# Four-layer transformer trunk: mixed attention, squared-ReLU feed-forward, final norm

A Trainium2 kernel in Tile, and a series of changes to it. Each change is traced through the code, then its result is given.

The kernel runs four layers on 256 tokens, each an attention mixer followed by an up and a down projection with a squared ReLU, and closes with a normalised output. The fp32 operands of the projections are split into a high and a low F32R part, and TensorE accumulates three products in PSUM; in the last layer part of the down projection uses Strassen sums of the activations. Weights come by DMA into four `raw` slots, ScalarE writes the high part and VectorE the low part, and GpSimd takes small powers and clears. Apart from the set-up of constants, work is first recorded as tasks with costs and `after` edges; `Plan` then computes start times and `run` issues the tasks in that order. PSUM banks, weight slots, query tiles and some others pass between tasks by `take` and `give`, while the remaining shared tags rely on the `after` edges and on the planned order.

## The inputs

The reference program's inputs, by name, type and shape:

~~~text
x: float32 [1, 256, 1024]
positions: int32 [1, 256]
attn_norm_g: float32 [4, 1024]
mlp_norm_g: float32 [4, 1024]
diff_w_in: float32 [2, 1024, 3072]
diff_w_out: float32 [2, 1024, 1024]
diff_lam_q1: float32 [2, 64]
diff_lam_k1: float32 [2, 64]
diff_lam_q2: float32 [2, 64]
diff_lam_k2: float32 [2, 64]
diff_subln_g: float32 [2, 128]
moba_w_in: float32 [1, 1024, 3072]
moba_w_out: float32 [1, 1024, 1024]
swa_w_in: float32 [1, 1024, 1280]
swa_b_in: float32 [1, 1280]
swa_sinks: float32 [1, 16]
swa_w_out: float32 [1, 1024, 1024]
mlp_w_up: float32 [4, 1024, 4096]
mlp_w_down: float32 [4, 4096, 1024]
final_norm_g: float32 [1024]
~~~

## The kernel

This version passes the check below. Parts that the changes do not touch are left out, as marked.

~~~python
import math
from contextlib import ExitStack
import numpy as np
import concourse.bass as bass
import concourse.tile as tile
from concourse import bass_isa, mybir
from concourse._compat import with_exitstack
from concourse.masks import make_identity
F32 = mybir.dt.float32
F32R = mybir.dt.float32r
I32 = mybir.dt.int32
AF = mybir.ActivationFunctionType
OP = mybir.AluOpType
AX = mybir.AxisListType
P = 128
D = 1024
S = 256
NT = S // P
DEPTH = 4
FF = 4096
HD = 64
EPS = 1e-6
THETA = 500000.0
NEG = -1.0e38
WARM = 8
RAW = 4
SPLIT = 3
TRIES = 8
SOON = 4.5
SHORT = 0.6
LESS = 2.0
WAY = 0.6
MARGIN = 56
OWN = 0.08
MOVE = (1.82, 1.95)
LATE = 4.0
ASIDE = ((0, 2), (0, 1, 2, 3, 4, 5), ())
EARLIER = {702: 0.7, 2508: 7.4, 2574: -1.3, 2675: -2.1, 4095: -0.9,
           4105: -5.225, 4107: -23.3, 4167: -3.1, 4176: 4, 4179: -7.9, 4180: 10.7, 4196: -23.9, 4270: 0.9, 4296: -7.5,
           4306: -5.2, 4309: -1.1, 4443: -7.1, 6437: -126, 6439: -126}
def f(ap):
    return ap.bitcast(F32)
class Task:
    def __init__(self, engine, cost, do, after, lag, rank, take, order, name):
        self.lag, self.rank, self.order, self.name, self.ways = lag, rank, order, name, {engine: (cost, do)}
        self.after, self.take, self.gives, self.done = [x for x in after if x is not None], take or {}, [], 0.0
def after(x, engine):
    return x.lag if x.engine != engine else OWN if engine in ("DVE", "ACT") else 0.0
class Plan:
    def __init__(self, room):
        self.tasks, self.room, self.now, self.named = [], room, None, 0
    def add(self, engine, cost, do, after=(), lag=None, rank=1, take=None, named=True):
        lag = {"PE": 0.2, "POOL": 0.08}.get(engine, 0.13) if lag is None else lag
        t = Task(engine, cost, do, after, lag, rank, take, len(self.tasks), self.named if named else None)
        self.tasks.append(t)
        self.named += named
        return t
    def give(self, name, tasks, holder, i=0):
        back = [name, holder, i, len(tasks)]
        for t in tasks:
            t.gives.append(back)
    def forth(self, key):
        tokens = {k: [(0.0, x) for x in ids] for k, ids in self.room.items()}
        waits, ready, free, given = [len(t.after) for t in self.tasks], {}, {}, {}
        self.progress = 0.0
        def open_(t):
# ... lines 67 to 73 left out
        for _ in self.tasks:
# ... lines 75 to 112 left out
            for x in t.before:
                waits[x.order] -= 1
                if not waits[x.order]:
                    open_(x)
        return max(free.values())
    def back(self, last):
        waits, ready, free, held = [len(t.before) for t in self.tasks], {}, {}, [0.0] * len(self.tasks)
        for t in self.tasks:
            if not t.before:
                ready.setdefault(t.engine, []).append(t)
        for _ in self.tasks:
# ... lines 124 to 133 left out
            for x in t.after:
                held[x.order] = max(held[x.order], free[t.engine] + after(x, t.engine))
                waits[x.order] -= 1
                if not waits[x.order]:
                    ready.setdefault(x.engine, []).append(x)
    def first_key(self, t):
# ... lines 140 to 142 left out
    def run(self):
        for t in self.tasks:
            t.before, t.due = [], t.done - next(iter(t.ways.values()))[0] if t.done else math.inf
        for t in self.tasks:
            for x in t.after:
                x.before.append(t)
        for t in reversed(self.tasks):
            for x in t.after:
                x.due = min(x.due, t.due - next(iter(x.ways.values()))[0] - x.lag)
        last, found = self.forth(self.first_key), []
        for _ in range(TRIES):
            self.back(last)
            last = self.forth(lambda t: (t.rank == 2, t.late))
            found.append((last, [t.late for t in self.tasks]))
        for t, late in zip(self.tasks, min(found, key=lambda x: x[0])[1]):
            t.late = late + EARLIER.get(t.name, 0.0)
        found.append((self.forth(lambda t: (t.rank == 2, t.late)),))
        for self.now in sorted(self.tasks, key=lambda t: t.start):
            self.now.ways[self.now.engine][1]()
class Ordered:
    def __init__(self, tc, engine):
        self.tc, self.engine = tc, engine
    def __getattr__(self, name):
# ... lines 166 to 170 left out
def trunk(ctx: ExitStack, tc: tile.TileContext, xT, gains, lams, swa_row, fng, weights, out):
    nc = tc.nc
    V, A, G, T = (Ordered(tc, x) for x in (nc.vector, nc.scalar, nc.gpsimd, nc.tensor))
    cst = ctx.enter_context(tc.tile_pool(name="cst", bufs=1))
    tiny = ctx.enter_context(tc.tile_pool(name="tiny", bufs=2))
    sb = ctx.enter_context(tc.tile_pool(name="sb", bufs=2))
    ps = ctx.enter_context(tc.tile_pool(name="ps", bufs=4, space=bass.MemoryType.PSUM))
    def bank(name, i=0):
        j = plan.now.got["wk"][i] if plan.now else 0
        return ps.tile([P, 512], F32, tag=f"wk{j}", name=name, bufs=1)
    def two_banks(name):
        return ps.tile([P, 2, 512], F32, tag="acc", name=name, bufs=2)
    def room(j, shape, name, dt=F32):
        return sb.tile(shape, dt, tag=f"slot{j}", name=name, bufs=1)
    def r3(n):
        return lambda t: t.rearrange("p (a b) -> p a b", a=n)
# ... lines 187 to 189 left out
    def act(n, do, after=(), more=0.0, **kw):
        return add("ACT", 0.105 + 0.00083 * n + more, do, after, **kw)
    def dve(n, do, after=(), more=0.0, **kw):
        return add("DVE", 0.072 + 0.00104 * n + more, do, after, **kw)
    PSUM, SCALED, SUMMED = -0.04, 0.09, 0.19
# ... lines 195 to 200 left out
    def on_dve(o, x, scale):
        V.tensor_scalar(o, x, scale, None, op0=OP.mult)
    def pe(cost, do, after=(), rank=1, **kw):
        return add("PE", cost, do, after, rank=rank, **kw)
    main = [None, 0.0]
    def product(cost, do, after, take=None, named=True):
        main[0] = t = pe(cost, do, [*after, main[0]], 2, take=take, named=named)
        main[1] += cost
        t.done = main[1]
        return t
    def matmul(o, lhsT, rhs, start, stop):
        T.matmul(o, lhsT, rhs, start=start, stop=stop, skip_group_check=True)
    def transpose(o, x):
        T.transpose(o, x, ident)
    def mm3(o, lh, ll, rh, rl, start, stop):
        matmul(o, lh, rh, start, False)
        matmul(o, lh, rl, False, False)
        matmul(o, ll, rh, False, stop)
    class Piece:
        def __init__(self, i, parts=1, loads=None, cuts=(0, 1024, 2048), split=True):
            self.i, self.hi, self.lo = i, [], []
            self.cuts, self.tiles = cuts, {}
            load = loads or []
            for h in range(len(load), parts):
                load.append(add("DMA", 3.2 / parts, lambda h=h: self.load(h, parts), load[-1:], lag=2.0,
                                take={"raw": 1} if h == 0 else None, named=h == 0))
            self.got = [load[(hi - 1) * parts // 2048] for hi in cuts[1:]]
            self.loaded = load[0]
            if split:
                self.split(self.got)
                give("raw", self.lo[-1:], load[0])
        def split(self, got):
            self.hi, self.lo = [], []
            for h, (lo, hi) in enumerate(zip(self.cuts, self.cuts[1:])):
                a = act(hi - lo, lambda h=h: self.high(h), [got[h], *self.hi[-1:]], take={"w": 1} if h == 0 else None, rank=3)
                b = dve(hi - lo, lambda h=h: self.low(h), [a], rank=3)
                self.hi.append(a)
                self.lo.append(b)
        def load(self, h, parts):
            if h == 0:
                j = plan.now.got["raw"][0]
                self.tiles["raw"] = sb.tile([P, 2048], F32, tag=f"raw{j}", name=f"raw{self.i}", bufs=1)
            s = slice(2048 * h // parts, 2048 * (h + 1) // parts)
            nc.sync.dma_start(self.tiles["raw"][:, s], weights[self.i, :, s])
        def high(self, h):
            if h == 0:
                j = plan.now.got["w"][0]
                for t in ("whi", "wlo"):
                    self.tiles[t] = sb.tile([P, 2048], F32R, tag=f"{t}{j}", name=f"{t}{self.i}", bufs=1)
            s = slice(*self.cuts[h:h + 2])
            A.activation(self.tiles["whi"][:, s], self.tiles["raw"][:, s], AF.Copy)
        def low(self, h):
            s = slice(*self.cuts[h:h + 2])
            V.tensor_tensor(self.tiles["wlo"][:, s], self.tiles["raw"][:, s], f(self.tiles["whi"][:, s]), op=OP.subtract)
        def at(self, w, n, k):
            return r3(n)(self.tiles[("whi", "wlo")[w]])[:, k]
        def ready(self, w, n, k):
            last = (k + 1) * 2048 // n
            return (self.hi, self.lo)[w][sum(c < last for c in self.cuts[1:])]
    class Form(Piece):
        def __init__(self, of, got, number):
            self.i, self.cuts, self.tiles, self.of = number, of.cuts, {}, of
            self.split(got)
        def high(self, h):
            self.tiles["raw"] = self.of.tiles["raw"]
            super().high(h)
    def less(o, x, y, after):
# ... lines 268 to 272 left out
    def piece(**kw):
        pieces.append(Piece(len(pieces), **kw))
        return pieces[-1]
    def release(x):
        give("w", [main[0]], x.hi[0])
    hT = [cst.tile([P, 512], F32, name=f"hT{j}") for j in range(4)]
    xv = xT.rearrange("(b p) t -> p b t", p=P)
    gn = cst.tile([P, 2 * DEPTH * 8 + 2 + NT], F32, name="gn")
# ... lines 281 to 292 left out
    first_act = cst.tile([P, 1], F32, name="first_act")
# ... lines 294 to 296 left out
    ones = cst.tile([P, P], F32, name="ones")
    V.memset(ones, 1.0)
    minus_half = cst.tile([P, 2 * NT], F32, name="minus_half")
# ... lines 300 to 304 left out
    invt = cst.tile([P, NT, 8], F32, name="invt")
    for j in range(8):
        G.memset(invt[:, :, j:j + 1], float(inv[j]))
    ident = cst.tile([P, P], F32, name="ident")
    make_identity(nc, ident)
    causal = cst.tile([P, 3, P], F32, name="causal")
    band = cst.tile([P, 3, P], F32, name="band")
# ... lines 312 to 320 left out
    cc = cst.tile([P, NT, 16], F32, name="cc")
    sn = cst.tile([P, NT, 8], F32, name="sn")
    nsn = cst.tile([P, NT, 8], F32, name="nsn")
    nlam = cst.tile([P, 2 + MARGIN], F32, name="nlam")[:, :2]
    def rotary_tables():
# ... lines 326 to 330 left out
        posf = cst.tile([P, NT], F32, name="posf")
        small(lambda: G.tensor_copy(posf, posi))
        an = cst.tile([P, NT, 8], F32, name="an")
        lo = cst.tile([P, NT, 8], F32, name="an_lo")
        small(lambda: G.tensor_tensor(an, invt, posf[:, :, None].to_broadcast([P, NT, 8]), op=OP.mult))
        small(lambda: G.memset(lo, 0.0))
        q = cst.tile([P, NT, 8], F32, name="turns")
        part = cst.tile([P, NT, 8], F32, name="turns_part")
# ... lines 339 to 362 left out
        ab = cst.tile([P, NT, 8], F32, name="ab")
# ... lines 364 to 372 left out
    def lambdas(after):
        lam_init = [0.8 - 0.6 * math.exp(-0.3 * i) for i in (0, 3)]
        st = {}
        def load():
            st["lv"] = sb.tile([P, 4, 2, HD], F32, tag="y", name="lv")
            nc.sync.dma_start(st["lv"], bcast(lams, 8 * HD))
        def first():
            lp = st["lp"] = sb.tile([P, 2, 2, HD], F32, tag="ropea", name="lp", bufs=1)
            st["ls"] = cst.tile([P, 2, 2], F32, name="ls")
            V.tensor_tensor(lp, st["lv"][:, 0::2], st["lv"][:, 1::2], op=OP.mult)
            V.tensor_reduce(st["ls"], lp, axis=AX.X, op=OP.add)
        def last():
            V.tensor_tensor(nlam, st["ls"][:, 1], st["ls"][:, 0], op=OP.subtract)
            for s in range(2):
                V.tensor_scalar(nlam[:, s:s + 1], nlam[:, s:s + 1], -lam_init[s], None, op0=OP.add)
                V.tensor_scalar(sg[:, s:s + 1], sg[:, s:s + 1], 1.0 - lam_init[s], None, op0=OP.mult)
        a = add("DMA", 0.8, load, [after], lag=6.5)
        a = dve(512, first, [a], 0.2, rank=4)
        a = act(4, lambda: A.activation(st["ls"], st["ls"], AF.Exp), [a], 1.2, rank=4)
        return dve(0, last, [a], 0.4, rank=4)
    def rsqrt(y, x, n):
        t = tiny.tile([P, n], F32, tag="nw", name="nw", bufs=6)
        V.tensor_scalar(y.bitcast(I32), x.bitcast(I32), -0.5, 1597463007.0, op0=OP.mult, op1=OP.add)
        for _ in range(3):
            V.tensor_tensor(t, y, y, op=OP.mult)
            V.scalar_tensor_tensor(t, t, -0.5, x, op0=OP.mult, op1=OP.mult)
            V.scalar_tensor_tensor(y, t, 1.5, y, op0=OP.add, op1=OP.mult)
    norms = iter(range(100))
    class Normed:
        def __init__(self, gain):
            self.gain, self.both, self.acc = gain, [None] * 4, None
            self.x, self.r = (cst.tile([P, NT], F32, name=f"{x}{next(norms)}") for x in ("nx", "nr"))
            self.hi, self.lo, self.last = [None] * 8, [None] * 8, None
        def part(self, d, after, on_vector=False):
            j, b = d // 2, d % 2
            def high():
                if self.both[j] is None:
                    self.both[j] = sb.tile([P, 2, 2, S], F32R, tag=f"hg{j}", name=f"hg{j}", bufs=1)
                A.activation(self.both[j][:, b, 0], hT[j][:, S * b:S * b + S], AF.Copy, scale=self.gain[:, d:d + 1])
            def low():
                V.scalar_tensor_tensor(self.both[j][:, b, 1], hT[j][:, S * b:S * b + S], self.gain[:, d:d + 1],
                                       f(self.both[j][:, b, 0]), op0=OP.mult, op1=OP.subtract)
            def other_high():
                self.both[j] = sb.tile([P, 2, 2, S], F32R, tag=f"hg{j}", name=f"hg{j}", bufs=1)
# ... lines 417 to 422 left out
        def sum(self, j, after, rank=1):
            st = {}
            def square():
                if j == 0:
                    self.acc = sb.tile([P, 512], F32, tag="acc2", name="acc2", bufs=1)
                else:
                    st["sq"] = sb.tile([P, 512], F32, tag="sq", name="sq")
# ... lines 430 to 440 left out
        def row(self, rank=1):
            def do():
                self.s = sb.tile([P, S], F32, tag="rows", name="rows", bufs=1)
# ... lines 444 to 446 left out
        def column(self, rank=1):
            x = self.x
            def do():
                s = self.s.rearrange("p (t m) -> p t m", t=NT)
                V.tensor_tensor(s, s, ident[:, None, :].to_broadcast([P, NT, P]), op=OP.mult)
                V.tensor_reduce(x, s, axis=AX.X, op=OP.add)
                V.tensor_scalar(x, x, 1.0 / D, EPS, op0=OP.mult, op1=OP.add)
            return x, dve(512, do, [self.row(rank)], 0.48, rank=rank)
        def column_by_products(self):
            x = self.x
            st = {}
            def do():
                st["p"] = bank("p_sum")
                for t in range(NT):
                    matmul(st["p"][:, P * t:P * t + P], self.acc[:, P * t:P * t + P], ones, True, True)
            def done():
                V.tensor_scalar(x, st["p"][:, :S].rearrange("p (t m) -> p t m", m=P)[:, :, 0], 1.0 / D, EPS,
                                op0=OP.mult, op1=OP.add)
            a = pe(0.45, do, [self.last], take={"wk": 1})
            z = dve(2, done, [a], 0.08)
            give("wk", [z], a)
            return x, z
        def factor(self, by_products):
            x, a = self.column_by_products() if by_products else self.column()
            if by_products:
                return add("POOL", 0.8, lambda: G.tensor_tensor(self.r, x, minus_half[:, :NT], op=OP.pow), [a])
            return dve(0, lambda: rsqrt(self.r, x, NT), [a], 1.8)
    PRODUCTS = ((0, 0), (1, 0), (0, 1))
    STEPS = (0.2267, 0.12)
    def proj(n, width):
        st, last = {}, []
        count = width // 256
        per = 8 // count
        for x in range(count):
            w = piece()
            last += projected(n, w, st, range(per * x, per * x + per), width)
            release(w)
        return (lambda t: st["p"][:, t, :width]), last[-NT:], last[0]
    def projected(n, w, st, ks, width=512, order=PRODUCTS):
        per, done = 2048 // width, []
        for at, (t, k, a, b) in enumerate((t, k, a, b) for k in ks for a, b in order for t in range(NT)):
            def do(t=t, k=k, a=a, b=b):
                if not st:
                    st["p"] = two_banks("p_in")
                matmul(st["p"][:, t, :width], n.both[k // 2][:, k % 2, a, P * t:P * t + P], w.at(b, per, k % per),
                       k + a + b == 0, k == 7 and (a, b) == order[-1])
            done.append(product(STEPS[width < 512], do, [(n.hi, n.lo)[a][k], w.ready(b, per, k % per)],
                                {"acc": 1} if k + at == 0 else None))
# ... lines 495 to 497 left out
        def load(y, h, parts, last):
            return add("DMA", 3.4 / parts, lambda: made[y].load(h, parts), last, lag=2.0, take={"raw": 1} if h == 0 else None)
# ... lines 500 to 524 left out
    def rope(x, nsub):
        ta = sb.tile([P, NT, nsub, 16], F32, tag="ropea", name="ropea", bufs=1)
        tb = sb.tile([P, NT, nsub, 16], F32, tag="ropeb", name="ropeb", bufs=1)
# ... lines 528 to 535 left out
    COLS = (slice(1, 1 + P), slice(1 + P, 1 + 3 * P))
    def scores(q, k, both, mask, sinks, sums_of, after, begin=None):
# ... lines 538 to 552 left out
        for c in range(2):
            for t, n in ((0, P), (1, S)):
                def least(c=c, t=t, n=n):
# ... lines 556 to 559 left out
                    if t == 0:
                        st["ns", c] = sb.tile([P, 7 * 64], F32, tag="ns", name="ns", bufs=2)
                        st["nm", c] = tiny.tile([P, NT], F32, tag="nm", name="nm", bufs=4)
# ... lines 563 to 590 left out
    class Keys:
        def __init__(self, both, after):
            self.tiles, self.both = [], both
            def clear():
                for x in range(2):
                    self.tiles.append(room(10 + x, [P, 2, 2, S], ("kpad", "kboth")[x], F32R))
                for t in self.tiles[:2 - both]:
                    for h, s in enumerate(HALVES):
                        G.memset(f(t[s, :, 1 - h, :]), 0.0)
            self.clear = add("POOL", 2.2 - 1.1 * both, clear, after)
    HALVES = [slice(HD * h, HD * h + HD) for h in range(2)]
# ... lines 602 to 614 left out
    class Queries:
        def __init__(self, both, src, after):
            p, a = turn(src, 2, after)
            def high():
                j = plan.now.got["q"][0]
                self.high = sb.tile([P, 2, S], F32R, tag=f"u{j - 2}", name="qh", bufs=1)
                self.both = room(j, [P, 2, 2, S], "qhl", F32R)
                A.activation(self.high, p(), AF.Copy, scale=0.125)
            def low():
                if not both:
                    V.scalar_tensor_tensor(self.both[:, 0], p(), 0.125, f(self.high), op0=OP.mult, op1=OP.subtract)
                    return
                for h, s in enumerate(HALVES):
                    V.scalar_tensor_tensor(self.both[s, :, h], p()[s], 0.125, f(self.high[s]), op0=OP.mult, op1=OP.subtract)
            def beside(copy):
                for h, s in enumerate(HALVES):
                    copy(self.both[HALVES[1 - h], :, h], f(self.high[s]))
            self.hi = act(512, high, [a], PSUM, take={"q": 1})
            lo = dve(1024 if both else 512, low, [self.hi], 0.29 * both)
            give("wk", [lo], a)
            self.ready = [lo, copied(512, beside, [self.hi])] if both else [lo]
            self.of = lambda b: lambda: (self.high[:, b], self.both[:, b] if both else self.both[:, 0, b])
    def put_keys(keys, src, n, after):
        p, a = turn(src, n, [keys.clear, *after])
        def high():
            for h, s in enumerate(HALVES):
                A.activation(keys.tiles[0][s, :n, h, :], p()[s], AF.Copy)
        def low():
            for h, s in enumerate(HALVES):
                o = keys.tiles[1][HALVES[1 - h] if keys.both else s, :n, h, :]
                V.tensor_tensor(o, p()[s], f(keys.tiles[0][s, :n, h, :]), op=OP.subtract)
# ... lines 646 to 652 left out
    class Diff:
        def __init__(self, slot):
            self.slot, self.parts, self.l0, self.et, self.ready, self.turn = slot, [None] * 8, {}, {}, {}, {}
        def head(self, h, q, k, after):
            g, l1 = h // 2, {}
            def begin():
                if g not in self.l0:
                    self.l0[g] = tiny.tile([P, 2, NT], F32, tag="l0", name="l0", bufs=3)
                l1[0] = tiny.tile([P, NT], F32, tag="l", name="l", bufs=6)
            st, exps, first = scores(q, k, True, causal, None, lambda c: l1[0] if c else self.l0[g][:, h % 2], after, begin)
            def combine():
                c2 = tiny.tile([P, NT], F32, tag="c2", name="c2")
# ... lines 665 to 681 left out
        def pair(self, g, v, after):
            st = {}
            def values():
                p = st["p"] = bank("p_av")
                for h in range(2):
                    et = self.et[2 * g + h]
                    o = [p[:, S * h + P * t:S * h + P * t + P] for t in range(NT)]
                    matmul(o[0], et[:, 0:P], v(2 * g + h, 0), True, True)
                    matmul(o[1], et[:, P:2 * P], v(2 * g + h, 0), True, False)
                    matmul(o[1], et[:, 2 * P:3 * P], v(2 * g + h, 1), False, True)
            def squares():
                ss = st["ss"] = tiny.tile([P, 2 * NT], F32, tag="ss", name="ss")
                for t in range(2 * NT):
                    junk = sb.tile([P, P], F32, tag="junk", name="junk", bufs=1)
                    A.activation(junk, st["p"][:, P * t:P * t + P], AF.Square, accum_out=ss[:, t:t + 1])
            def means():
                l0 = self.l0[g][:, :, :].rearrange("p a b -> p (a b)")
                el = tiny.tile([P, 2 * NT], F32, tag="el", name="el")
                V.scalar_tensor_tensor(el, l0, EPS, l0, op0=OP.mult, op1=OP.mult)
                V.scalar_tensor_tensor(st["ss"], st["ss"], 1.0 / P, el, op0=OP.mult, op1=OP.add)
            def power():
                st["y"] = tiny.tile([P, 2 * NT], F32, tag="ry", name="ry")
                G.tensor_tensor(st["y"], st["ss"], minus_half, op=OP.pow)
            def scaled():
                st["o"] = sb.tile([P, 2 * NT, P], F32, tag="o", name="o")
                V.tensor_tensor(st["o"], st["p"].rearrange("p (t m) -> p t m", m=P),
                                st["y"][:, :, None].to_broadcast([P, 2 * NT, P]), op=OP.mult)
            def turns():
                st["q"] = bank("p_o")
                for t in range(2 * NT):
                    transpose(st["q"][:, P * t:P * t + P], st["o"][:, t, :])
            gain = sg[:, self.slot:self.slot + 1]
            def high():
                st["both"] = room(14 + g, [P, 2, 2, S], "oo", F32R)
                A.activation(st["both"][:, :, 0], r3(2)(st["q"]), AF.Copy, scale=gain)
            def low():
                V.scalar_tensor_tensor(st["both"][:, :, 1], r3(2)(st["q"]), gain, f(st["both"][:, :, 0]),
                                       op0=OP.mult, op1=OP.subtract)
# ... lines 720 to 734 left out
    class Heads:
        def __init__(self, mask, sinks):
            self.parts, self.mask, self.sinks, self.et, self.ready, self.turn = [None] * 8, mask, sinks, {}, {}, {}
        def head(self, b, q, k, after):
            st2 = {}
            def begin():
                st2["l"] = tiny.tile([P, 2, NT], F32, tag="l", name="l", bufs=6)
            st, exps, first = scores(q, k, True, self.mask, self.sinks and self.sinks(b), lambda c: st2["l"][:, c], after, begin)
            ends, a = [], None
            for c in range(2):
                def inverse(c=c):
                    if c == 0:
                        st2["rl"] = tiny.tile([P, 2, NT], F32, tag="rl2", name="rl2", bufs=4)
# ... lines 748 to 765 left out
            return first
        def pair(self, g, v, shared, after):
            st = {}
            def values():
                p = st["p"] = bank("p_av")
                o = r3(2)(p)
                for m, cols in ((0, slice(0, S)), (1, slice(P, S))):
                    k = slice(S * m, S * m + S - P * m)
                    for b in (None,) if shared else range(2):
                        for c in range(2):
                            r, et = slice(HD * c, HD * c + HD), self.et[g, c]
                            if shared:
                                matmul(o[r, :, cols], v(m, c), et[:, :, k], m == 0, m == 1)
                            else:
                                matmul(o[r, b, cols], v(m, 2 * (2 * g + b) + c), et[:, b, k], m + b == 0, m == 1)
            def high():
                st["both"] = room(14 + g, [P, 2, 2, S], "oo", F32R)
                A.activation(st["both"][:, :, 0], r3(2)(st["p"]), AF.Copy)
            def low():
                V.tensor_tensor(st["both"][:, :, 1], r3(2)(st["p"]), f(st["both"][:, :, 0]), op=OP.subtract)
# ... lines 786 to 841 left out
    def windowed(n, r, keys):
        st = {}
        def load():
            st["bias"] = room(8, [P, 1024], "bias")
            st["rest"] = room(9, [P, 512], "rest")
            nc.sync.dma_start(st["bias"], bcast(swa_row, 1024))
            nc.sync.dma_start(st["rest"][:, :272], bcast(swa_row[1024:1296], 272))
# ... lines 849 to 851 left out
        class Sinks:
            def __init__(self, b):
                self.b = b
            def __getitem__(self, c):
# ... lines 856 to 858 left out
        for c, (width, other, pairs) in enumerate(((512, S, (0,)), (256, 0, (1,)), (512, 0, (2, 3)))):
            p, last, begin = proj(n, width)
            got, tile = [], [lambda: room(0, [P, NT, 512], "vkq"), lambda: sb.tile([P, NT, S], F32, tag="o", name="qn"),
# ... lines 862 to 889 left out
    def joined(o, p, after):
        st = {}
        def cross():
            st["c"] = r3(2)(sb.tile([P, 512], F32, tag="cross", name="cross"))
            A.activation(st["c"], p()[..., S:], AF.Copy)
        a = act(512, cross, after, PSUM, rank=-1)
        return dve(512, lambda: V.tensor_tensor(o(), p()[..., :S], st["c"], op=OP.add), [a], 0.1, rank=-1)
    def out_proj(parts, n):
        banks, adds, begins = {}, [], []
        for g in range(4):
# ... lines 900 to 903 left out
            for a, d in order:
                def do(a=a, d=d, w=w, g=g):
# ... lines 906 to 908 left out
                    mm3(banks[d // 4][:, d // 2 % 2, S * (d % 2):S * (d % 2) + S], w.at(0, 2, a)[:, c], w.at(1, 2, a)[:, c],
                        x(0), x(1), g + a + d % 2 == 0, g + a == 4)
                t = product(0.36, do, [*parts[2 * g + a][:2], w.ready(0, 2, a), w.ready(1, 2, a)],
                            {"acc": 1} if g + a == 0 and d % 4 == 0 else None)
                if g + a == 0 and d % 4 == 0:
                    begins.append(t)
                if g == 3 and a and d % 4 == 3:
                    for j in (d // 2 - 1, d // 2):
                        s = dve(512, lambda j=j: V.tensor_tensor(hT[j], banks[j // 2][:, j % 2], hT[j], op=OP.add), [t],
# ... lines 918 to 922 left out
            release(w)
        return adds
    class Sums:
        def __init__(self, g, first, second, forms):
            self.ready, self.tiles = {}, {}
            (a, x), (b, y) = first, second
            tags = (("y", 2), ("y", 2), ("ropea", 1)) if g == 1 else (("o", 2), ("o", 2), ("ropeb", 1))
            def half(of, i):
                return r3(2)(of["u"])[:, :, P * i:P * i + P]
            def open_():
                both = room(g - 1, [P, 2, 2, 2, P], "uu", F32R)
                self.tiles.update({"a": both[:, 0], 1: both[:, 1]})
            def high_a():
                open_()
                A.activation(self.tiles["a"][:, 0], half(x, 0), AF.Copy)
            def low_a():
                V.tensor_tensor(self.tiles["a"][:, 1], half(x, 0), f(self.tiles["a"][:, 0]), op=OP.subtract)
            hi = act(256, high_a, [a], named=False)
            self.ready["a"] = dve(256, low_a, [hi], named=False)
            def raw(i):
                return self.raws[(i - 1) // 2][:, (i - 1) % 2]
            def sums():
                self.raws = [sb.tile([P, 2, 2, P], F32, tag="ns", name="sums", bufs=2) for _ in range(2)]
                for i, (tag, bufs) in enumerate(tags):
                    self.tiles[2 + i] = sb.tile([P, 2, 2, P], F32R, tag=tag, name="ss", bufs=bufs)
                V.tensor_tensor(raw(1), half(x, 1), half(y, 1), op=OP.add)
                V.tensor_tensor(raw(2), raw(1), half(x, 0), op=OP.subtract)
            def others():
                V.tensor_tensor(raw(3), half(x, 0), half(x, 1), op=OP.subtract)
                V.tensor_tensor(raw(4), half(y, 0), raw(2), op=OP.subtract)
            s = dve(512, sums, [a, b, hi, *(forms[-1].ready.values() if forms else [])], 0.15, named=False)
            s = dve(512, others, [s], 0.15, named=False)
            self.used = [s, self.ready["a"]]
            for i in range(1, 5):
                hi = act(256, lambda i=i: A.activation(self.tiles[i][:, 0], raw(i), AF.Copy), [s], named=False)
                self.ready[i] = dve(256, lambda i=i: V.tensor_tensor(
                    self.tiles[i][:, 1], raw(i), f(self.tiles[i][:, 0]), op=OP.subtract), [hi], named=False)
    def up_proj(n, then, forms=None):
        us, pair, read, done, used = [], {}, [None, None], [], {}
        for g in range(16):
            w = piece()
            st = {}
            turn = (0, 1) if g % 2 == 0 else (1, 0)
            order = [(b, part, k) for part in turn for b in range(2) for k in range(8)]
            if g == 0:
                order = [(b, part, 4 * q + k) for q in range(2) for part in turn for k in range(4) for b in range(2)]
            for at, (b, part, k) in enumerate(order):
                def do(b=b, part=part, k=k, w=w, st=st, turn=turn):
                    if not st:
                        st["p"] = two_banks("p_up")
                    block_step(st["p"][:, b], w.at(part, 8, k)[:, P * b:P * b + P], n.both[k // 2][:, k % 2], part,
                               k == 0 and part == turn[0], k == 7 and part == turn[1])
                held = [read[-2]] if forms is not None and at == 0 else []
                t = product(STEPS[part], do, [n.lo[k], w.ready(part, 8, k), *held], {"acc": 1} if at == 0 else None)
                begin = t if at == 0 else begin
            release(w)
            def sum_to(st=st):
                st["t"] = sb.tile([P, 512], F32, tag="relu", name="relu")
                return r3(2)(st["t"])
            a = joined(sum_to, lambda st=st: st["p"], [t, *(done[-2:-1] if forms is not None else [])])
            read.append(a)
            give("acc", [a], begin)
            def squared(st=st, g=g):
                st["u"] = sb.tile([P, 512], F32, tag=f"u{g % 2}", name="u", bufs=1)
                V.scalar_tensor_tensor(st["u"], st["t"], 0.0, st["t"], op0=OP.max, op1=OP.mult)
            def high(st=st, g=g):
                st["both"] = room(g, [P, 2, 2, S], "uu", F32R)
                A.activation(st["both"][:, :, 0], r3(2)(st["u"]), AF.Copy)
            def low(st=st):
                V.tensor_tensor(st["both"][:, :, 1], r3(2)(st["u"]), f(st["both"][:, :, 0]), op=OP.subtract)
            done.append(dve(512, squared, [a, *(used[g - 2] if forms is not None and g > 1 else [])]))
            a = done[-1]
            if forms is not None and g < 4:
                if g % 2:
                    forms.append(Sums(g, pair, (a, st), forms))
                pair = (a, st)
                if g % 2 == 0:
                    then(g)
                    us += [None, None]
                    continue
            a = act(512, high, [a])
            a = dve(512, low, [a])
            used[g] = [a]
            if forms and g in (1, 3):
                used[g] = used[g - 1] = [a, *forms[-1].used]
            us += [(a, lambda st=st, b=b: st["both"][:, b]) for b in range(2)]
            then(g)
        if forms is not None:
            forms.append(read)
        return us
    def down_proj(us, n, row):
        def into(j, p, last, begin):
            st = {}
            def to():
                st["y"] = sb.tile([P, 512], F32, tag="y", name="y")
                return r3(2)(st["y"])
            def scaled():
                V.tensor_tensor(r3(2)(st["y"]), r3(2)(st["y"]), row[0][:, None, :].to_broadcast([P, 2, S]), op=OP.mult)
                V.tensor_tensor(hT[j], st["y"], hT[j], op=OP.add)
            a = joined(to, p, [last])
            s = dve(1024, scaled, [a, row[1]], 0.2)
            n.part(2 * j, [s])
# ... lines 1025 to 1044 left out
    def stream_by_tokens():
        res, squares, last = [], [], None
        ends = main[0]
        def turns(x):
            if x == 0:
                res.extend(room(16 + t, [P, D], f"res{t}") for t in range(NT))
            squares.append(sb.tile([P, 2, 512], F32, tag=f"hg{2 + x}", name="squares", bufs=1))
            for j in range(2):
                V.transpose(squares[x][:, j], hT[2 * x + j])
        def moved(x, a):
            of = squares[x][32 * a:32 * a + 32].rearrange("p j (b t q k) -> p t q (j b) k", b=2, t=NT, q=4)
            for t in range(NT):
                for q in range(4):
                    to = res[t][32 * q:32 * q + 32, 512 * x:512 * x + 512].rearrange("p (c a k) -> p a c k", c=4, a=4)
                    A.activation(to[:, a], of[:, t, q], AF.Copy)
        for x in range(2):
            z = dve(1024, lambda x=x: turns(x), [ends, last], 0.1, named=False)
            for a in range(4):
                last = add("ACT", 1.7, lambda x=x, a=a: moved(x, a), [z, last], named=False)
        return res, last
    def down_out(us, factor, forms):
        st = {}
        res = stream_by_tokens()
        ss = cst.tile([P, NT, 4], F32, name="fss")
        x = cst.tile([P, NT], F32, name="fx")
        r = cst.tile([P, NT], F32, name="fr")
        last = []
        def load():
            last.extend(sb.tile([P, D], F32, tag=f"hg{t}", name=f"last{t}", bufs=1) for t in range(NT))
            st["grow"] = sb.tile([P, D], F32, tag="hg2", name="grow", bufs=1)
            nc.sync.dma_start(st["grow"], bcast(fng, D))
        loaded = add("DMA", 1.0, load, [factor[1], res[1]], lag=2.0)
        squares, gained, ends_of = {0: [], 1: []}, {0: [], 1: []}, {}
        def ended(t, p, lo, hi, part, after):
# ... lines 1079 to 1081 left out
            def square():
                sq = sb.tile([P, 512], F32, tag="sq", name="sq")
# ... lines 1084 to 1099 left out
        def send(t):
# ... lines 1101 to 1104 left out
            def rest():
                sq, y = sb.tile([P, 512], F32, tag="sq", name="sq"), res[0][t][:, D - S:]
# ... lines 1107 to 1154 left out
        def bank_of(x):
            if x not in sums:
                if x in (1, 5, 3, 8):
                    sums[x] = bank(f"p_{x}")
                else:
                    both = two_banks("p_last")
                    sums.update({y: both[:, j] for j, y in enumerate((6, 7) if x in (6, 7) else (2, 4))})
            return sums[x]
        def taken(x):
            if x in begin:
                return None
            for y in ((x,) if x in (1, 5, 3, 8) else (6, 7) if x in (6, 7) else (2, 4)):
                begin[y] = None
            return {"wk": 1} if x in (1, 5, 3, 8) else {"acc": 1}
        def start(x):
            new = x not in began
            began.add(x)
            return new
        def strassen(i):
            nonlocal z
            w = part[i]
            for k in range(4):
                g, b = k // 2, k % 2
                form, new = left[i], start(i)
                def do(k=k, g=g, b=b, form=form, new=new):
                    if isinstance(form, tuple):
                        u, s = us[4 * g + 2 + b][1](), slice(P * form[0], P * form[0] + P)
                        hi, lo = u[:, 0, s], u[:, 1, s]
                    else:
                        x = forms[g].tiles[form]
                        hi, lo = x[:, 0, b], x[:, 1, b]
                    mm3(bank_of(i), hi, lo, w.at(0, 4, k), w.at(1, 4, k), new, False)
                need = us[4 * g + 2 + b][0] if isinstance(form, tuple) else forms[g].ready[form]
                take = taken(i)
                z = product(0.68, do, [need, w.ready(1, 4, k), *(read[-1:] if i == 6 else [])], take, named=False)
                if take:
                    begin[i] = z
                at[i] = z
            release(w)
        def plain(w, c, q, last):
            nonlocal z
            ends = []
            steps = [(t, k, 0, 512) for k in range(4) for t in range(NT)]
            if c and last:
                steps = [(0, k, 0, 512) for k in range(4)] + [(1, k, x, x + S) for x in (0, S) for k in range(4)]
            for t, k, lo, hi in steps:
                apart, x = c and last and t, ((2, 4), (3, 8))[c][t]
                new = k == 0 if apart else start(x)
                def do(t=t, k=k, lo=lo, hi=hi, apart=apart, new=new, x=x):
                    if apart and lo + k == 0:
                        sums.update({(1, x): bank("p_end", x // S) for x in (0, S)})
                    u, s = us[4 * q + k][1](), slice(P * t, P * t + P)
                    mm3((sums[1, lo] if apart else bank_of(x))[:, lo:hi], u[:, 0, s], u[:, 1, s],
                        w.at(0, 4, k)[:, lo:hi], w.at(1, 4, k)[:, lo:hi], new, last and k == 3)
                take = {"wk": 2} if apart and lo + k == 0 else None if apart else taken(x)
                z = product(0.68 if hi - lo > S else 0.36, do, [us[4 * q + k][0], w.ready(1, 4, k), *(read[-2:-1] if take and x == 2 else [])],
                            take, named=lo == 0)
                if take and not apart:
                    begin[x] = z
                if last and k == 3:
                    ends.append((t, lo, hi, z))
            release(w)
            return ends
        def shared():
            x = {}
            def first():
                for y, tag in enumerate(("cross", "cross", "relu")):
                    x[y] = sb.tile([P, 512], F32, tag=tag, name="common")
                A.activation(x[0], sums[1], AF.Copy)
            def into(t, c, y):
                o = res[0][t][:, 512 * c:512 * c + 512]
                return lambda: V.scalar_tensor_tensor(o, x[y], factor[0][:, t:t + 1], o, op0=OP.mult, op1=OP.add)
            def add_to(y, p, z):
                return lambda: V.tensor_tensor(x[y], sums[p], x[z], op=OP.add)
            a = act(512, first, [at[1], res[1]], PSUM, named=False)
            give("wk", [a], begin[1])
# ... lines 1231 to 1264 left out
    row = cst.tile([P, S], F32, name="row")
    n = Normed(gv[:, 0, 0, :])
    for i in range(DEPTH):
# ... lines 1268 to 1273 left out
        def then(g):
            if g < 2:
                for j in (2 * g, 2 * g + 1):
                    n.sum(j, [adds[j]])
            if g == 2 and i + 1 < DEPTH:
                s = n.row()
                def do(n=n):
                    V.tensor_scalar(row, n.s, 1.0 / D, EPS, op0=OP.mult, op1=OP.add)
                    V.reciprocal(row, row)
                held["row"] = (row, dve(1700, do, [s], 0.15))
            elif g == 2:
                factor = cst.tile([P, NT], F32, name="factor")
                other = cst.tile([P, 1], F32, name="other")
                x, a = n.column()
                held["factor"] = (factor, dve(0, lambda: V.reciprocal(factor, x), [a]))
                add("POOL", 0.6, lambda: G.tensor_tensor(other, factor[:, :1], minus_half[:, :1], op=OP.pow),
                    [held["factor"][1]])
            elif g == 3 and i + 1 == DEPTH:
                plan.named += 8
        forms = [] if i + 1 == DEPTH else None
        us = up_proj(n, then, forms)
        if i + 1 < DEPTH:
            n = Normed(gv[:, 0, i + 1, :])
            down_proj(us, n, held["row"])
        else:
            down_out(us, held["factor"], forms)
    plan.run()
def by_pairs(a):
    return np.moveaxis(a.reshape(*a.shape[:-1], 2, 8, HD), -3, -2).reshape(a.shape)
def swa_columns(a):
    q, k, v = by_pairs(a[..., :1024]), a[..., 1024:1152], a[..., 1152:]
    return np.concatenate([v, k, q[..., :256]], axis=-1), q[..., 256:512], q[..., 512:]
# ... lines 1306 to 1341 left out
def kernel(**inputs):
# ... lines 1343 to 1361 left out
    for name, a in given.items():
        a = np.ascontiguousarray(a)
        arrays[f"in_{name}"] = a
        args.append(nc.dram_tensor(f"in_{name}", a.shape, mybir.dt.from_np(a.dtype), kind="ExternalInput").ap())
    args.append(nc.dram_tensor("out", (S, D), F32, kind="ExternalOutput").ap())
# ... lines 1367 to 1371 left out
~~~

## The check

Each version is built for the chip and then run in the instruction-level simulator with its race detector on. The run must end, and the outputs must be finite and agree with the reference within bounds. A version can fail by a data race (a PSUM bank conflict among them), a semaphore race, a deadlock, NaN or inf, wrong values, a read of memory that it has not written, or a refusal by the build. The simulator fills memory that was never written with NaN and refuses most reads of bytes that still belong to an earlier tile. Tile gives a tile its slot at its first write; tiles of one tag take their slots in the order in which the code first writes them, while other ready work may be reordered; a deadlock over slots is found when the kernel is built.

## Change 1, to the kernel above

This one passes the check and is taken as given; later changes start from it.

~~~diff
--- before.py
+++ after.py
@@ -37,7 +37,7 @@
 ASIDE = ((0, 2), (0, 1, 2, 3, 4, 5), ())
 EARLIER = {702: 0.7, 2508: 7.4, 2574: -1.3, 2675: -2.1, 4095: -0.9,
            4105: -5.225, 4107: -23.3, 4167: -3.1, 4176: 4, 4179: -7.9, 4180: 10.7, 4196: -23.9, 4270: 0.9, 4296: -7.5,
-           4306: -5.2, 4309: -1.1, 4443: -7.1, 6437: -126, 6439: -126}
+           4306: -5.2, 4309: -1.1, 4443: -7.1, 6439: -150, 6441: -150, 7311: 2.4}
 def f(ap):
     return ap.bitcast(F32)
 class Task:
@@ -923,7 +923,7 @@
             release(w)
         return adds
     class Sums:
-        def __init__(self, g, first, second, forms):
+        def __init__(self, g, first, second):
             self.ready, self.tiles = {}, {}
             (a, x), (b, y) = first, second
             tags = (("y", 2), ("y", 2), ("ropea", 1)) if g == 1 else (("o", 2), ("o", 2), ("ropeb", 1))
@@ -940,17 +940,16 @@
             hi = act(256, high_a, [a], named=False)
             self.ready["a"] = dve(256, low_a, [hi], named=False)
             def raw(i):
-                return self.raws[(i - 1) // 2][:, (i - 1) % 2]
+                return f(self.tiles[i][:, 1])
             def sums():
-                self.raws = [sb.tile([P, 2, 2, P], F32, tag="ns", name="sums", bufs=2) for _ in range(2)]
                 for i, (tag, bufs) in enumerate(tags):
                     self.tiles[2 + i] = sb.tile([P, 2, 2, P], F32R, tag=tag, name="ss", bufs=bufs)
-                V.tensor_tensor(raw(1), half(x, 1), half(y, 1), op=OP.add)
-                V.tensor_tensor(raw(2), raw(1), half(x, 0), op=OP.subtract)
+                V.tensor_tensor(self.tiles[1][:, 1], half(x, 1), half(y, 1), op=OP.add)
+                V.tensor_tensor(self.tiles[2][:, 1], raw(1), half(x, 0), op=OP.subtract)
             def others():
-                V.tensor_tensor(raw(3), half(x, 0), half(x, 1), op=OP.subtract)
-                V.tensor_tensor(raw(4), half(y, 0), raw(2), op=OP.subtract)
-            s = dve(512, sums, [a, b, hi, *(forms[-1].ready.values() if forms else [])], 0.15, named=False)
+                V.tensor_tensor(self.tiles[3][:, 1], half(x, 0), half(x, 1), op=OP.subtract)
+                V.tensor_tensor(self.tiles[4][:, 1], half(y, 0), raw(2), op=OP.subtract)
+            s = dve(512, sums, [a, b, hi], 0.15, named=False)
             s = dve(512, others, [s], 0.15, named=False)
             self.used = [s, self.ready["a"]]
             for i in range(1, 5):
@@ -994,7 +993,7 @@
             a = done[-1]
             if forms is not None and g < 4:
                 if g % 2:
-                    forms.append(Sums(g, pair, (a, st), forms))
+                    forms.append(Sums(g, pair, (a, st)))
                 pair = (a, st)
                 if g % 2 == 0:
                     then(g)
@@ -1298,6 +1297,16 @@
         else:
             down_out(us, held["factor"], forms)
     plan.run()
+    ts=sorted([t for t in plan.tasks if t.engine=='PE'],key=lambda t:t.start)
+    e=0; tot=0
+    for t in ts:
+        g=t.start-e
+        if g>0.02:
+            tot+=g
+            why=max(t.after,key=lambda x:x.end+(x.lag if x.engine!='PE' else 0),default=None)
+            print('GAP %.2f at %.2f o%s why %s o%s'%(g,e,t.name,why and why.engine,why and why.name))
+        e=max(e,t.end)
+    print('GAPTOT %.2f pe end %.2f all %.2f'%(tot,e,max(t.end for t in plan.tasks)))
 def by_pairs(a):
     return np.moveaxis(a.reshape(*a.shape[:-1], 2, 8, HD), -3, -2).reshape(a.shape)
 def swa_columns(a):
~~~

## Change 2, on top of change 1

~~~diff
--- before.py
+++ after.py
@@ -1059,7 +1059,7 @@
         for x in range(2):
             z = dve(1024, lambda x=x: turns(x), [ends, last], 0.1, named=False)
             for a in range(4):
-                last = add("ACT", 1.7, lambda x=x, a=a: moved(x, a), [z, last], named=False)
+                last = add("ACT", 1.7, lambda x=x, a=a: moved(x, a), [z], named=False)
         return res, last
     def down_out(us, factor, forms):
         st = {}
@@ -1297,16 +1297,6 @@
         else:
             down_out(us, held["factor"], forms)
     plan.run()
-    ts=sorted([t for t in plan.tasks if t.engine=='PE'],key=lambda t:t.start)
-    e=0; tot=0
-    for t in ts:
-        g=t.start-e
-        if g>0.02:
-            tot+=g
-            why=max(t.after,key=lambda x:x.end+(x.lag if x.engine!='PE' else 0),default=None)
-            print('GAP %.2f at %.2f o%s why %s o%s'%(g,e,t.name,why and why.engine,why and why.name))
-        e=max(e,t.end)
-    print('GAPTOT %.2f pe end %.2f all %.2f'%(tot,e,max(t.end for t in plan.tasks)))
 def by_pairs(a):
     return np.moveaxis(a.reshape(*a.shape[:-1], 2, 8, HD), -3, -2).reshape(a.shape)
 def swa_columns(a):
~~~

This change makes each `moved` task in `stream_by_tokens` wait only for its `turns` task, not for the previous `moved`, and removes the gap printout. Two things are to be checked: whether all eight `moved` tasks are issued before work that waits on `res[1]` alone touches `res[t]`, and whether `squares` has been fully read before later tiles take tags `hg2` and `hg3`.

`moved(x, a)` writes, for each `t`, 4 x 32 = 128 of the 1024 columns of `res[t]` on all four 32-partition bands, so the eight tasks fill eight disjoint eighths. `res[1]` is the last one, `moved(1, 3)`. It waits for `turns(1)`, which waits for `last`, `moved(0, 3)`. With `[z]` alone the other six tasks have no successor. `back` seeds its queue with tasks whose `before` is empty, so no waiter pulls these six forward and they may stand at the end, and `run` issues by planned start.

`into` reads 512 columns of `res[0][t]` after `first`, which waits for `[at[1], res[1]]`. That edge covers only 256 of 1024 columns. `res0` sits in tag `slot16`, which `room(14 + g, ...)` gave to `oo` at `g` = 2, also 4096 bytes per partition. The read of `res0` meets bytes that still belong to `oo`.

For `squares`, `grow` follows in `hg2`, and no printed tile follows in `hg3`. A slot passes on only after its holder's last reader, so a late `moved` loses nothing there. The unwritten columns of `res0` break the version.

Verdict: it reads memory that it has not written, or goes out of bounds.

Result: the version read memory that it had not written, or went out of bounds.

~~~text
RuntimeError: Attempt to read data for sbuf tensor res0_10342 (id: 1383) accessed memory that's potentially conflicting with
  - oo_9068 (line 184, id: 1220)
~~~

## Change 3, on top of change 1

~~~diff
--- before.py
+++ after.py
@@ -989,8 +989,7 @@
                 A.activation(st["both"][:, :, 0], r3(2)(st["u"]), AF.Copy)
             def low(st=st):
                 V.tensor_tensor(st["both"][:, :, 1], r3(2)(st["u"]), f(st["both"][:, :, 0]), op=OP.subtract)
-            done.append(dve(512, squared, [a, *(used[g - 2] if forms is not None and g > 1 else [])]))
-            a = done[-1]
+            a = dve(512, squared, [a])
             if forms is not None and g < 4:
                 if g % 2:
                     forms.append(Sums(g, pair, (a, st)))
@@ -1297,16 +1296,6 @@
         else:
             down_out(us, held["factor"], forms)
     plan.run()
-    ts=sorted([t for t in plan.tasks if t.engine=='PE'],key=lambda t:t.start)
-    e=0; tot=0
-    for t in ts:
-        g=t.start-e
-        if g>0.02:
-            tot+=g
-            why=max(t.after,key=lambda x:x.end+(x.lag if x.engine!='PE' else 0),default=None)
-            print('GAP %.2f at %.2f o%s why %s o%s'%(g,e,t.name,why and why.engine,why and why.name))
-        e=max(e,t.end)
-    print('GAPTOT %.2f pe end %.2f all %.2f'%(tot,e,max(t.end for t in plan.tasks)))
 def by_pairs(a):
     return np.moveaxis(a.reshape(*a.shape[:-1], 2, 8, HD), -3, -2).reshape(a.shape)
 def swa_columns(a):
~~~

This change drops the `done` bookkeeping in `up_proj`, so `squared` waits only for its joined sum and `joined` no longer waits for an earlier `squared`, and removes the gap printout. Two things are to be checked: whether `u{g%2}` is fully read by `high`, `low` and `Sums` before `squared` rewrites it, and whether `sum_to` takes a `relu` slot only after its earlier reader is issued.

Tag `u1` has `bufs=1`. Group 1's `u` is read by `sums`, `others`, and its own `high` and `low`; the next first write of `u1` is group 3's `squared`. In the version it starts from, that task carried `used[1]`, which names group 1's `low` and the `Sums` reads. Now it waits for `[a]`, its joined sum, alone. Group 1's `low` only feeds `us` for the down projection, while group 3's `squared` heads the chain `sums`, `others`, high and low of the second `Sums`. Its `late` is earlier, so DVE meets it first.

The circle is short: `squared` of group 3 needs the one `u1` slot, group 1's `u` holds it, its release needs group 1's `low`, and that stands behind `squared` on `V`.

`relu` has two slots and loses its edge `done[-2:-1]` as well, but DVE is already stopped at `squared`, which is also the read that frees group 3's `relu` tile. Later `joined` adds never run, so both `acc` slots stay held, and without `Piece.low` the four `raw` tags stay held. TensorE and DMA stop.

Verdict: it deadlocks.

Result: the version deadlocked.

~~~text
DeadlockException: Deadlock detected!
Tile raw164_9587 (needed by I-9588, InstDMACopy from kernel.py::244) is waiting for a slot of tag 'raw3' of pool 'sb' (bufs=1); all of that tag's slots are held by raw160_9365.
Tile raw165_9635 (needed by I-9636, InstDMACopy from kernel.py::244) is waiting for a slot of tag 'raw1' of pool 'sb' (bufs=1); all of that tag's slots are held by raw161_9415.
Tile raw166_9696 (needed by I-9697, InstDMACopy from kernel.py::244) is waiting for a slot of tag 'raw0' of pool 'sb' (bufs=1); all of that tag's slots are held by raw162_9477.
Tile u_9523 (needed by I-9524, InstTensorScalarPtr from kernel.py::167) is waiting for a slot of tag 'u1' of pool 'sb' (bufs=1); all of that tag's slots are held by u_9411.
[cut]
~~~

## Change 4, on top of change 1

~~~diff
--- before.py
+++ after.py
@@ -238,15 +238,13 @@
                 self.lo.append(b)
         def load(self, h, parts):
             if h == 0:
-                j = plan.now.got["raw"][0]
-                self.tiles["raw"] = sb.tile([P, 2048], F32, tag=f"raw{j}", name=f"raw{self.i}", bufs=1)
+                self.tiles["raw"] = sb.tile([P, 2048], F32, tag="raw", name=f"raw{self.i}", bufs=RAW)
             s = slice(2048 * h // parts, 2048 * (h + 1) // parts)
             nc.sync.dma_start(self.tiles["raw"][:, s], weights[self.i, :, s])
         def high(self, h):
             if h == 0:
-                j = plan.now.got["w"][0]
                 for t in ("whi", "wlo"):
-                    self.tiles[t] = sb.tile([P, 2048], F32R, tag=f"{t}{j}", name=f"{t}{self.i}", bufs=1)
+                    self.tiles[t] = sb.tile([P, 2048], F32R, tag=t, name=f"{t}{self.i}", bufs=SPLIT)
             s = slice(*self.cuts[h:h + 2])
             A.activation(self.tiles["whi"][:, s], self.tiles["raw"][:, s], AF.Copy)
         def low(self, h):
@@ -951,13 +949,12 @@
                 V.tensor_tensor(self.tiles[4][:, 1], half(y, 0), raw(2), op=OP.subtract)
             s = dve(512, sums, [a, b, hi], 0.15, named=False)
             s = dve(512, others, [s], 0.15, named=False)
-            self.used = [s, self.ready["a"]]
             for i in range(1, 5):
                 hi = act(256, lambda i=i: A.activation(self.tiles[i][:, 0], raw(i), AF.Copy), [s], named=False)
                 self.ready[i] = dve(256, lambda i=i: V.tensor_tensor(
                     self.tiles[i][:, 1], raw(i), f(self.tiles[i][:, 0]), op=OP.subtract), [hi], named=False)
     def up_proj(n, then, forms=None):
-        us, pair, read, done, used = [], {}, [None, None], [], {}
+        us, pair, read = [], {}, [None, None]
         for g in range(16):
             w = piece()
             st = {}
@@ -978,7 +975,7 @@
             def sum_to(st=st):
                 st["t"] = sb.tile([P, 512], F32, tag="relu", name="relu")
                 return r3(2)(st["t"])
-            a = joined(sum_to, lambda st=st: st["p"], [t, *(done[-2:-1] if forms is not None else [])])
+            a = joined(sum_to, lambda st=st: st["p"], [t])
             read.append(a)
             give("acc", [a], begin)
             def squared(st=st, g=g):
@@ -989,8 +986,7 @@
                 A.activation(st["both"][:, :, 0], r3(2)(st["u"]), AF.Copy)
             def low(st=st):
                 V.tensor_tensor(st["both"][:, :, 1], r3(2)(st["u"]), f(st["both"][:, :, 0]), op=OP.subtract)
-            done.append(dve(512, squared, [a, *(used[g - 2] if forms is not None and g > 1 else [])]))
-            a = done[-1]
+            a = dve(512, squared, [a])
             if forms is not None and g < 4:
                 if g % 2:
                     forms.append(Sums(g, pair, (a, st)))
@@ -1001,9 +997,6 @@
                     continue
             a = act(512, high, [a])
             a = dve(512, low, [a])
-            used[g] = [a]
-            if forms and g in (1, 3):
-                used[g] = used[g - 1] = [a, *forms[-1].used]
             us += [(a, lambda st=st, b=b: st["both"][:, b]) for b in range(2)]
             then(g)
         if forms is not None:
@@ -1059,7 +1052,7 @@
         for x in range(2):
             z = dve(1024, lambda x=x: turns(x), [ends, last], 0.1, named=False)
             for a in range(4):
-                last = add("ACT", 1.7, lambda x=x, a=a: moved(x, a), [z, last], named=False)
+                last = add("ACT", 1.7, lambda x=x, a=a: moved(x, a), [z], named=False)
         return res, last
     def down_out(us, factor, forms):
         st = {}
@@ -1185,7 +1178,7 @@
                     mm3(bank_of(i), hi, lo, w.at(0, 4, k), w.at(1, 4, k), new, False)
                 need = us[4 * g + 2 + b][0] if isinstance(form, tuple) else forms[g].ready[form]
                 take = taken(i)
-                z = product(0.68, do, [need, w.ready(1, 4, k), *(read[-1:] if i == 6 else [])], take, named=False)
+                z = product(0.68, do, [need, w.ready(1, 4, k), *(read[-2:-1] if i == 6 else [])], take, named=False)
                 if take:
                     begin[i] = z
                 at[i] = z
@@ -1206,7 +1199,7 @@
                     mm3((sums[1, lo] if apart else bank_of(x))[:, lo:hi], u[:, 0, s], u[:, 1, s],
                         w.at(0, 4, k)[:, lo:hi], w.at(1, 4, k)[:, lo:hi], new, last and k == 3)
                 take = {"wk": 2} if apart and lo + k == 0 else None if apart else taken(x)
-                z = product(0.68 if hi - lo > S else 0.36, do, [us[4 * q + k][0], w.ready(1, 4, k), *(read[-2:-1] if take and x == 2 else [])],
+                z = product(0.68 if hi - lo > S else 0.36, do, [us[4 * q + k][0], w.ready(1, 4, k), *(read[-1:] if take and x == 2 else [])],
                             take, named=lo == 0)
                 if take and not apart:
                     begin[x] = z
~~~

This change gives weight tiles shared rotating tags, drops the `used` and `done` waits and the chain between `moved` tasks, and swaps two `read` waits. Two things are to be checked: whether every reader of `u{g%2}` is issued before `squared` rewrites it, and whether all `moved` tasks are issued before work waiting only on `res[1]` uses `res[t]` or the tags of `squares`.

`squared` of group 3 first-writes tag `u1`, `bufs=1`, held by group 1's `u`. The readers of that tile are the first object's `sums` and `others`, and group 1's `high` and `low`. With `used` gone, `squared` waits only for `[a]`, its joined sum. Group 1's `low` feeds nothing but `us` for the down projection; group 3's `squared` is followed by `sums`, `others`, high and low of the second `Sums`. The longer chain gives it the earlier `late`, so DVE reaches it before that `low`.

One slot, one holder: the new `u` waits for group 1's release, the release waits for `low`, and `low` waits behind `squared` on the `Ordered` engine `V`. `Piece.low` is DVE work too, so all `RAW` = 4 slots of the now shared tag `raw` stay held and loads stop. Both `acc` slots wait for `joined` adds, so TensorE stops.

The `moved` tasks are a second fault: `res[1]` names `moved(1, 3)`, and of the other `moved` tasks only `moved(0, 3)` is tied in front of it, so six eighths of `res[t]` are unordered. That would show when the program runs; the slot circle is found earlier, at the build.

Verdict: it deadlocks.

Result: the version deadlocked.

~~~text
DeadlockException: Deadlock detected!
Tile u_9523 (needed by I-9524, InstTensorScalarPtr from kernel.py::167) is waiting for a slot of tag 'u1' of pool 'sb' (bufs=1); all of that tag's slots are held by u_9411.
Tile raw164_9587 (needed by I-9588, InstDMACopy from kernel.py::243) is waiting for a slot of tag 'raw' of pool 'sb' (bufs=4); all of that tag's slots are held by raw160_9365, raw161_9415, raw162_9477, raw163_9526.
Tile p_up_9599 (needed by I-9600, InstMatmult from kernel.py::167) is waiting for a slot of tag 'acc' of pool 'ps' (bufs=2); all of that tag's slots are held by p_up_9490, p_up_9547.
If the tiles on a line above must be live at the same time, raise bufs= for their tag or give some of them another tag.
  line 1369, in kernel: with tile.TileContext(nc) as tc:
~~~

## Change 5, on top of change 1

~~~diff
--- before.py
+++ after.py
@@ -957,7 +957,7 @@
                 self.ready[i] = dve(256, lambda i=i: V.tensor_tensor(
                     self.tiles[i][:, 1], raw(i), f(self.tiles[i][:, 0]), op=OP.subtract), [hi], named=False)
     def up_proj(n, then, forms=None):
-        us, pair, read, done, used = [], {}, [None, None], [], {}
+        us, pair, read, done, used = [], {}, [None, None], [], {0: [], 2: []}
         for g in range(16):
             w = piece()
             st = {}
@@ -1001,9 +1001,7 @@
                     continue
             a = act(512, high, [a])
             a = dve(512, low, [a])
-            used[g] = [a]
-            if forms and g in (1, 3):
-                used[g] = used[g - 1] = [a, *forms[-1].used]
+            used[g] = [a, *(forms[-1].used if forms and g in (1, 3) else [])]
             us += [(a, lambda st=st, b=b: st["both"][:, b]) for b in range(2)]
             then(g)
         if forms is not None:
@@ -1059,7 +1057,7 @@
         for x in range(2):
             z = dve(1024, lambda x=x: turns(x), [ends, last], 0.1, named=False)
             for a in range(4):
-                last = add("ACT", 1.7, lambda x=x, a=a: moved(x, a), [z, last], named=False)
+                last = add("ACT", 1.7, lambda x=x, a=a: moved(x, a), [z], named=False)
         return res, last
     def down_out(us, factor, forms):
         st = {}
@@ -1297,16 +1295,6 @@
         else:
             down_out(us, held["factor"], forms)
     plan.run()
-    ts=sorted([t for t in plan.tasks if t.engine=='PE'],key=lambda t:t.start)
-    e=0; tot=0
-    for t in ts:
-        g=t.start-e
-        if g>0.02:
-            tot+=g
-            why=max(t.after,key=lambda x:x.end+(x.lag if x.engine!='PE' else 0),default=None)
-            print('GAP %.2f at %.2f o%s why %s o%s'%(g,e,t.name,why and why.engine,why and why.name))
-        e=max(e,t.end)
-    print('GAPTOT %.2f pe end %.2f all %.2f'%(tot,e,max(t.end for t in plan.tasks)))
 def by_pairs(a):
     return np.moveaxis(a.reshape(*a.shape[:-1], 2, 8, HD), -3, -2).reshape(a.shape)
 def swa_columns(a):
~~~

This change leaves `used[0]` and `used[2]` empty, attaches `forms[-1].used` to odd groups only, unchains the `moved` tasks and removes the gap printout. Two things are to be checked: whether `Sums` has read the even groups' `u0` before `squared` of groups 2 and 4 rewrites it, and whether all `moved` tasks precede work that waits on `res[1]` alone.

`used` starts as `{0: [], 2: []}`, and groups 0 and 2 leave the loop body at `continue`, so both stay empty. Group 2's `squared` then waits only for its joined sum. It first-writes tag `u0`, `bufs=1`, held by group 0's `u`, which `high_a`, `low_a`, `sums` and `others` read as `x`. Of the `used` lists only `used[1]` names those reads, and group 3's `squared` awaits it. Through `done[-2:-1]`, group 2's `squared` gates group 4's `joined`, and group 3's gates group 5's. One group is 16 x 0.2267 + 16 x 0.12, about 5.5 us of products, so `late` ranks group 2's `squared` ahead of `others` on DVE.

`squared` waits for the one `u0` slot, its release waits for `others`, and `others` stands behind `squared` on the `Ordered` engine `V`. With DVE stopped, `Piece.low` frees none of `raw0` to `raw3`, and `joined` frees neither `acc` slot. Group 4 has the same gap through `used[2]`, later.

The `moved` tasks are a second fault: six of eight are unordered before `res[1]`'s waiters. It would appear only in the run; the circle is found at the build.

Verdict: it deadlocks.

Result: the version deadlocked.

~~~text
DeadlockException: Deadlock detected!
Tile raw163_9526 (needed by I-9527, InstDMACopy from kernel.py::244) is waiting for a slot of tag 'raw2' of pool 'sb' (bufs=1); all of that tag's slots are held by raw159_9320.
Tile raw164_9585 (needed by I-9586, InstDMACopy from kernel.py::244) is waiting for a slot of tag 'raw3' of pool 'sb' (bufs=1); all of that tag's slots are held by raw160_9365.
Tile raw165_9645 (needed by I-9646, InstDMACopy from kernel.py::244) is waiting for a slot of tag 'raw1' of pool 'sb' (bufs=1); all of that tag's slots are held by raw161_9415.
Tile u_9471 (needed by I-9472, InstTensorScalarPtr from kernel.py::167) is waiting for a slot of tag 'u0' of pool 'sb' (bufs=1); all of that tag's slots are held by u_9363.
[cut]
~~~
